# A change to a kernel

A Trainium2 kernel in Tile. Each change is traced through the code before it is run; then its result is given, and at the end why.

## The inputs

From the reference program:

~~~python
D_MODEL = 1024
BATCH = 1
SEQ = 512
DEPTH = 2
N_MIXERS = 2
N_HGRN_LAYERS = (DEPTH + 1) // 2
N_ATTN_LAYERS = DEPTH // 2
HGRN_EXPAND = 128
HGRN_HEADS = D_MODEL // HGRN_EXPAND
HGRN_HEAD_K = HGRN_EXPAND
HGRN_HEAD_V = D_MODEL // HGRN_HEADS
HGRN_CHUNK = 32
ATTN_HEAD_DIM = 64
ATTN_HEADS = D_MODEL // (2 * ATTN_HEAD_DIM)
ATTN_BLOCK = 128
ROPE_THETA = 10000.0
MOE_GROUPS = 4
MOE_EXPERTS_PER_GROUP = 8
MOE_EXPERTS = MOE_GROUPS * MOE_EXPERTS_PER_GROUP
MOE_TOP_K = 2
MOE_FF = D_MODEL // 2
MOE_BLOCK = 256
DEEPNORM_ALPHA = (2 * DEPTH) ** 0.25
DEEPNORM_BETA = (8 * DEPTH) ** -0.25
NORM_EPS = 1e-5
kernel_name = "hybrid_hgrn2_diffattn_hmoe_deepnorm"
_drawn_inputs = setup_inputs
def setup_inputs(seed: int = 0) -> dict:
    key = jax.random.key(seed)
    ks = jax.random.split(key, 24)
    D, F, E = D_MODEL, MOE_FF, MOE_EXPERTS
    nrm = lambda k, shape, s: jax.random.normal(k, shape, jnp.float32) * s
    hgrn_w_in = nrm(ks[6], (N_HGRN_LAYERS, D, 4 * D), D ** -0.5)
    hgrn_w_in = hgrn_w_in.at[:, :, 2 * D:3 * D].multiply(DEEPNORM_BETA)
    attn_w_in = nrm(ks[10], (N_ATTN_LAYERS, D, 3 * D), D ** -0.5)
    attn_w_in = attn_w_in.at[:, :, 2 * D:].multiply(DEEPNORM_BETA)
    return {
        "x": nrm(ks[0], (BATCH, SEQ, D), 1.0),
        "c": nrm(ks[1], (BATCH, D), 1.0),
        "ada_w": nrm(ks[2], (DEPTH, D, 6 * D), 0.5 * D ** -0.5),
        "ada_b": nrm(ks[3], (DEPTH, 6 * D), 0.02),
        "ln_g": 1.0 + nrm(ks[4], (DEPTH, 2, D), 0.02),
        "ln_b": nrm(ks[5], (DEPTH, 2, D), 0.02),
        "hgrn_w_in": hgrn_w_in,
        "hgrn_w_out": nrm(ks[7], (N_HGRN_LAYERS, D, D), DEEPNORM_BETA * D ** -0.5),
        "hgrn_lb": nrm(ks[8], (N_HGRN_LAYERS, HGRN_HEADS * HGRN_HEAD_K), 0.5),
        "hgrn_norm_w": 1.0 + nrm(ks[9], (N_HGRN_LAYERS, HGRN_HEAD_V), 0.02),
        "attn_w_in": attn_w_in,
        "attn_w_out": nrm(ks[11], (N_ATTN_LAYERS, D, D), DEEPNORM_BETA * D ** -0.5),
        "attn_lambda": nrm(ks[12], (N_ATTN_LAYERS, 4, ATTN_HEAD_DIM), 0.1),
        "attn_subln_w": 1.0 + nrm(ks[13], (N_ATTN_LAYERS, 2 * ATTN_HEAD_DIM), 0.02),
        "router_g_w": nrm(ks[14], (DEPTH, D, MOE_GROUPS), D ** -0.5),
        "router_g_b": nrm(ks[15], (DEPTH, MOE_GROUPS), 0.01),
        "router_e_w": nrm(ks[16], (DEPTH, D, E), D ** -0.5),
        "router_e_b": nrm(ks[17], (DEPTH, E), 0.01),
        "moe_w1": nrm(ks[18], (DEPTH, E, D, F), D ** -0.5),
        "moe_w3": nrm(ks[19], (DEPTH, E, D, F), D ** -0.5),
        "moe_w2": nrm(ks[20], (DEPTH, E, F, D), DEEPNORM_BETA * F ** -0.5),
    }
def setup_inputs(seed=0):
    import zlib
    import numpy as np
    out = dict(_drawn_inputs(seed))
    spreads = {}
    factors = {'ada_b': 4.767,
     'hgrn_norm_w': 146.846,
     'attn_lambda': 8.0,
     'attn_subln_w': 110.116,
     'router_g_b': 198.155,
     'router_e_b': 168.593}
    for name, (base, spread) in spreads.items():
        noise = np.random.default_rng([zlib.crc32(name.encode()), seed]).standard_normal(out[name].shape)
        drawn = base * np.exp(spread * noise) if base else spread * noise
        out[name] = __import__('jax').numpy.asarray(drawn.astype(out[name].dtype))
    for name, factor in factors.items():
        out[name] = (out[name] * factor).astype(out[name].dtype)
    return out
~~~

## The kernel

This version passes the check below. Parts that the changes do not touch are left out, as marked.

~~~python
import functools
import math
from contextlib import ExitStack
import concourse.bass as bass
import concourse.tile as tile
from concourse import mybir
from concourse._compat import with_exitstack
F32 = mybir.dt.float32
F32R = mybir.dt.float32r
BF16 = mybir.dt.bfloat16
I32 = mybir.dt.int32
U8 = mybir.dt.uint8
AF = mybir.ActivationFunctionType
OP = mybir.AluOpType
AX = mybir.AxisListType
PSUM = bass.MemoryType.PSUM
DRAM = bass.MemoryType.DRAM
D = 1024
S = 512
P = 128
NT = S // P
ND = D // P
FF = 512
NF = FF // P
NE = 32
NG = 4
NI = 39
NIP = 40
TINY = 16
BIG = 3.0e38
# ... lines 31 to 38 left out
def make_consts(K):
    nc, pool = K.nc, K.consts
    K.ones_f = pool.tile([P, P], F32, name="ones_f")
    nc.vector.memset(K.ones_f, 1.0)
    K.jp = pool.tile([P, P], I32, name="jp")
    nc.gpsimd.iota(K.jp, pattern=[[1, P]], base=0, channel_multiplier=-1)
    K.ident = pool.tile([P, P], F32, name="ident")
    nc.vector.tensor_scalar(K.ident, K.jp, 0.0, None, op0=OP.is_equal)
    K.before = pool.tile([P, P], BF16, name="before")
    nc.vector.tensor_scalar(K.before, K.jp, 0.0, None, op0=OP.is_gt)
    K.ones_b = pool.tile([P, P], BF16, name="ones_b")
    nc.vector.memset(K.ones_b, 1.0)
    K.iota_f = pool.tile([P, P], F32, name="iota_f")
    nc.gpsimd.iota(K.iota_f, pattern=[[1, P]], base=0, channel_multiplier=0,
                   allow_small_or_imprecise_dtypes=True)
    K.iota = pool.tile([P, 2], F32, name="iota_p")
    K.iota_p = K.iota[:, 0:1]
    nc.gpsimd.iota(K.iota_p, pattern=[[0, 1]], base=0, channel_multiplier=1,
                   allow_small_or_imprecise_dtypes=True)
    K.desc = pool.tile([P, NE], F32, name="desc")
    nc.gpsimd.iota(K.desc, pattern=[[-1, NE]], base=NE, channel_multiplier=0,
                   allow_small_or_imprecise_dtypes=True)
    K.tokm = pool.tile([P, 2, NT], F32, name="tokm")
    nc.gpsimd.iota(K.tokm, pattern=[[0, 2], [1, NT]], base=-8, channel_multiplier=0,
                   allow_small_or_imprecise_dtypes=True)
    K.spare = K.iota[:, 1:2]
    nc.vector.tensor_scalar(K.spare, K.iota_p, float(S), None, op0=OP.add)
def rsqrt(*args):
    drain(rsqrt_steps(*args))
def rsqrt_steps(K, pool, out, v, n, table=False):
# ... lines 69 to 74 left out
        nc.vector.tensor_scalar(out.bitcast(I32), v.bitcast(I32), 1, None, op0=OP.logical_shift_right)
        nc.vector.tensor_scalar(out.bitcast(I32), out.bitcast(I32), -1.0, float(0x5F3759DF),
                                op0=OP.mult, op1=OP.add)
    for _ in range(1 if table else 3):
# ... lines 79 to 89 left out
    for _ in range(n):
        K.nc.tensor.matmul(out, K.ident, K.ident, start=True, stop=True)
def weave(main, *others):
    due = [0.0] * len(others)
    for n, _ in enumerate(main):
# ... lines 95 to 100 left out
def drain(*gens):
    for g in gens:
        for _ in g:
            pass
def alternate(*gens):
    live = list(gens)
# ... lines 107 to 112 left out
def drain_of(g):
    drain(g)
# ... lines 115 to 119 left out
class Stream:
    def __init__(self, K, blocks, hi=None, lo=None):
        self.K, self.todo, self.ready = K, [(b, j) for b in blocks for j in range(4)], []
        self.hi, self.lo = hi, lo
        self.raws = []
    def fetch(self, n):
        while len(self.raws) < n and self.todo:
            blk, j = self.todo.pop(0)
            raw = self.K.stage.tile([P, 1024], F32, name="raw", bufs=12)
            self.K.nc.sync.dma_start(raw, blk[:, j * 1024:(j + 1) * 1024])
            self.raws.append((raw, j))
    def ahead(self, n):
        while len(self.ready) < n and (self.raws or self.todo):
            K, nc = self.K, self.K.nc
            self.fetch(1)
            raw, j = self.raws.pop(0)
            if self.hi is None:
                hi = K.wp.tile([P, 2, 512], F32R, name="w_hi", bufs=4)
                lo = K.wp.tile([P, 2, 512], F32R, name="w_lo", bufs=4)
            else:
                hi, lo = self.hi[:, 2 * j:2 * j + 2, :], self.lo[:, 2 * j:2 * j + 2, :]
            raw2 = raw.rearrange("p (k n) -> p k n", k=2)
            nc.scalar.activation(hi, raw2, AF.Copy)
            K.lo_eng.tensor_tensor(lo, raw2, hi.bitcast(F32), OP.subtract)
            self.ready.append((hi, lo))
    def take(self):
        self.ahead(3)
        return self.ready.pop(0)
def wout(K, l):
    K.wout = [Stream(K, [K.w_out[l][h]]) for h in range(2)]
# ... lines 150 to 153 left out
    w.hi, w.lo = (K.wp.tile([P, ND, 512], F32R, name=n) for n in ("hh", "hl"))
# ... lines 155 to 158 left out
def proj(K, st, psum, hh, hl, rows, done, late=False):
# ... lines 160 to 181 left out
def proj_rows(K, st, psum, hh, hl, done):
    nc = K.nc
    st.ahead(4)
    W = [st.ready.pop(0) for _ in range(4)]
# ... lines 186 to 202 left out
        w = K.stage.tile([P, 1024], F32, name="raw", bufs=12)
# ... lines 204 to 231 left out
        w = K.stage.tile([P, 1024], F32, name="raw", bufs=12)
# ... lines 233 to 269 left out
def hgrn(K, pool, psum, st, hh, hl, o):
# ... lines 271 to 284 left out
    def consts():
# ... lines 286 to 326 left out
    def scan(h):
# ... lines 328 to 330 left out
            return psum.tile([P, 4, P], F32, name="sc", bufs=2)
        sc = scores()
# ... lines 333 to 340 left out
        for i in range(9):
            m = 1 << i
            nb = S // (2 * m)
            sc = scores()
# ... lines 345 to 418 left out
    mod = ada(K, psum, "ada", [(0, i, h, float(i == 4), None) for i in (2, 4, 3, 5) for h in range(2)]
              + [(1, i, h, float(i), K.h1s[1] if i else K.h1b[1]) for i in (0, 1) for h in range(2)])
    b0 = block(False, q_done(0))
    K.start = consts
# ... lines 423 to 426 left out
    K.lo_eng = nc.gpsimd
# ... lines 428 to 430 left out
    K.lo_eng = nc.vector
    drain(s)
    K.wsteps = wout(K, 0)
    weave(chain(proj_rows(K, st, psum, hh, hl, g_done(1))), (finish(4, 4), 1.0), (mod, 1.0))
    drain(mod)
    next(K.wsteps)
    load_table(K, AF.Sqrt)
def attn_consts(K):
    nc, pool = K.nc, K.consts
    t = K.stage.tile([P, 1024], F32, name="raw", bufs=12)
    lp, pr = (t[:, i * 256:i * 256 + 256].rearrange("p (a b) -> p a b", a=4) for i in range(2))
# ... lines 442 to 460 left out
    K.attn = nlam, wn, cos, sin, ident_b, causal
def attention(K, pool, psum, st, hh, hl, o):
# ... lines 463 to 466 left out
    T, due = {}, []
    def qk_done(name, half):
        def f(t, ps):
            if t == 0:
                T[name, half] = pool.tile([P, 4, S], F32, name=name, bufs=2)
            dst = T[name, half]
            pv = ps.rearrange("p (m w d) -> p m w d", m=8, w=2)
            tt = K.stage.tile([P, 1024], F32, name="raw", bufs=12)
# ... lines 475 to 481 left out
            def turn():
                tr = psum.tile([P, 4, P], F32, name="tr")
                for h in range(4):
                    nc.tensor.transpose(tr[:, h, :], tf[:, h * P:(h + 1) * P], K.ident)
                nc.scalar.activation(dst[:, :, t * P:(t + 1) * P], tr, AF.Copy)
# ... lines 487 to 492 left out
    def heads(half, units, tags, after):
        qT, kT = T["qT", half], T["kT", half]
        U = {}
        def score(u):
# ... lines 497 to 499 left out
            sc = []
# ... lines 501 to 507 left out
        def probs(u):
            h, t, n, sc = U[u]
            z = pool.tile([P, 10], F32, name="st", bufs=4)
            mx, nm, l, c, cc = (z[:, 2 * j:2 * j + 2] for j in range(5))
            p = K.stage.tile([P, 1024], F32, name="raw", bufs=12).rearrange("p (m n) -> p m n", m=2)
# ... lines 513 to 519 left out
        def mix(u):
# ... lines 521 to 565 left out
        for _ in range(n):
# ... lines 567 to 570 left out
        for _ in steps:
# ... lines 572 to 577 left out
    mod = ada(K, psum, "po", [(1, i, h, float(i == 4), None) for i in (2, 4, 3, 5) for h in range(2)])
    K.scratch = Ctx()
    K.scratch.lng, K.scratch.lnb = (v[1].rearrange("p t n -> p (t n)")[:, j * D:(j + 1) * D] for j in range(2))
    yield proj_rows(K, st, psum, hh, hl, qk_done("qT", 0))
    weave(chain(block(qk_done("kT", 0)), block(v_done(0))), (mod, 0.6), (K.rows, 0.3))
    drain(K.rows)
    s0 = heads(0, [(h, t) for h in range(4) for t in range(NT)], lambda u: ["sc0", "sc1"], {15: finish(0, 0, 4)})
    K.lo_eng = nc.gpsimd
    weave(chain(block(qk_done("qT", 1)), block(qk_done("kT", 1))), (s0, 0.6), (mod, 0.7))
    drain(s0)
    drain(mod)
# ... lines 589 to 592 left out
    weave(turning(proj_rows(K, st, psum, hh, hl, v_done(1))), (s1, 0.9), (f, 1.0))
    weave(s1, (w, 0.8), (f, 1.0))
    load_table(K, AF.Sqrt)
    drain(f)
    K.wsteps = chain(w, finish(1, NT - 1, 1, True))
def row_bcast(K, pool, name, src, t=None):
    t = pool.tile([P, D], F32, name=name) if t is None else t
    K.nc.sync.dma_start(t, src.to_broadcast([P, D]))
    return t
def moments(K, pool, r, bufs=2):
    nc = K.nc
    bs = pool.tile([P, 2, 6], F32, name="bs", bufs=2)
    for h in range(2):
        nc.vector.bn_stats(bs[:, h, :], r[:, h * 512:(h + 1) * 512])
    mv = pool.tile([P, 4], F32, name="mv", bufs=bufs)
    nc.vector.bn_aggr(mv[:, 0:2], bs.rearrange("p a b -> p (a b)"))
    nc.vector.tensor_scalar(mv[:, 1:2], mv[:, 1:2], EPS, None, op0=OP.add)
    return mv
def norm_stats(K, pool, r):
# ... lines 612 to 632 stand in the diff
        lng = row_bcast(K, pool, "lng", ln_g[l, 0:1, :])
        lnb = row_bcast(K, pool, "lnb", ln_b[l, 0:1, :])
        h2 = K.stage.tile([P, D], F32, name="raw", bufs=12)
        nc.gpsimd.tensor_tensor(h2, lnb, A1, OP.mult)
        nc.gpsimd.tensor_tensor(B1, h2, B1, OP.add)
        nc.gpsimd.tensor_tensor(A1, lng, A1, OP.mult)
        for w in (lng, lnb):
            nc.gpsimd.tensor_scalar(w, w, ALPHA, None, op0=OP.mult)
        nc.gpsimd.dma_start(xd[S:S + P, :], lnb)
        lg_ps = psum.tile([P, NT, 64], F32, name="lg_ps")
        O, H = {}, {}
        def transposes(t):
            oh = pool.tile([P, ND, P], F32R, name="oh", bufs=2)
            ol = pool.tile([P, ND, P], F32R, name="ol", bufs=2)
            for half in range(2):
                tp = psum.tile([P, 4, P], F32, name="otp", bufs=2)
                for j in range(4):
                    k = half * 4 + j
                    nc.tensor.transpose(tp[:, j, :], o[:, t, k * P:(k + 1) * P], K.ident)
                c = slice(half * 4, half * 4 + 4)
                nc.scalar.activation(oh[:, c, :], tp, AF.Copy)
                nc.vector.tensor_tensor(ol[:, c, :], tp, oh[:, c, :].bitcast(F32), OP.subtract)
# ... lines 655 to 661 stand in the diff
                W = K.wout[h].ready
                for k in range(ND):
                    hi, lo = W[k // 2]
                    for n, (x, w) in enumerate(((oh, hi), (ol, hi), (oh, lo))):
                        nc.tensor.matmul(y, x[:, k, :], w[:, k % 2, :], start=(k == 0 and n == 0),
                                         stop=(k == ND - 1 and n == 2))
# ... lines 668 to 677 stand in the diff
                nc.vector.scalar_tensor_tensor(h2[:, c], h2[:, c], mv[:, 2:3], B1[:, c], op0=OP.mult, op1=OP.add)
            nc.gpsimd.dma_start(h2d[t * P:(t + 1) * P, :], h2)
            nc.vector.scalar_tensor_tensor(mv[:, 3:4], mv[:, 0:1], -1.0, mv[:, 2:3], op0=OP.mult, op1=OP.mult)
            H[t] = h2
            return mv
        def rows(t, r, xt, mv):
            nc.scalar.activation(xt, r, AF.Identity, bias=mv[:, 3:4], scale=mv[:, 2:3])
            nc.gpsimd.tensor_tensor(xt, xt, lng, OP.mult)
            nc.gpsimd.tensor_tensor(xt, xt, lnb, OP.add)
            nc.gpsimd.dma_start(xd[t * P:(t + 1) * P, :], xt)
        def logits(t):
            h2 = H.pop(t)
            hT = pool.tile([P, ND, P], F32, name="hT")
            for half in range(2):
                tp = psum.tile([P, 4, P], F32, name="otp", bufs=2)
                for j in range(4):
                    k = half * 4 + j
                    nc.tensor.transpose(tp[:, j, :], h2[:, k * P:(k + 1) * P], K.ident)
                if half:
                    nc.vector.tensor_copy(hT[:, 4:8, :], tp)
                else:
                    nc.scalar.activation(hT[:, 0:4, :], tp, AF.Copy)
            for k in range(ND):
                nc.tensor.matmul(lg_ps[:, t, 0:36], hT[:, k, :], wr[:, k, :], start=(k == 0), stop=(k == ND - 1))
        K.lo_eng = nc.vector
        next(K.wsteps, None)
        transposes(0)
        drain(K.wsteps)
# ... lines 706 to 733 stand in the diff
    rc_ps = rt_ps[:, 0:128].rearrange("p (t e) -> p t e", t=NT)
    cnt_ps = rt_ps[:, 128:160]
    tt_ps = rt_ps[0:3, 160:160 + NIP + 8]
    tab_ps = rt_ps[:, 256:256 + 3 * NIP].rearrange("p (a i) -> p a i", a=3)
    def onehot(src, n, m, eq, cand, cm, out):
        nc.vector.tensor_reduce(m, src, AX.X, OP.max)
        nc.vector.tensor_tensor(eq, src, m[:, :, None].to_broadcast([P, NT, n]), OP.is_equal)
        nc.vector.tensor_tensor(cand, eq, K.desc[:, None, NE - n:].to_broadcast([P, NT, n]), OP.mult)
        nc.vector.tensor_reduce(cm, cand, AX.X, OP.max)
        nc.vector.tensor_tensor(out, cand, cm[:, :, None].to_broadcast([P, NT, n]), OP.is_equal)
    gm, cm = tile_(S1, "gm"), tile_(S1, "cm")
    eqg, cg, og, dg = (tile_([P, NT, NG], n) for n in ("eqg", "cg", "og", "dg"))
    onehot(G, NG, gm, eqg, cg, cm, og)
    nc.vector.tensor_scalar(og, og, 1.0, BIG, op0=OP.subtract, op1=OP.mult)
    fold = mp.tile([P, D], F32, name="fold")
    Em, eqe, ce, rc = (fold[:, i * 128:i * 128 + 128].rearrange("p (t e) -> p t e", t=NT) for i in range(4))
    tmp, tmp2 = (fold[:, i * 256:i * 256 + 256].rearrange("p (k t e) -> p k t e", k=2, t=NT) for i in (2, 3))
    nc.vector.tensor_tensor(Em.rearrange("p t (g e) -> p t g e", g=NG),
                            lg[:, :, NG:36].rearrange("p t (g e) -> p t g e", g=NG),
                            og[:, :, :, None].to_broadcast([P, NT, NG, NE // NG]), OP.add)
    M = tile_([P, 2, NT, NE], "M")
    m12 = tile_([P, 2, NT], "m12")
    onehot(Em, NE, m12[:, 0, :], eqe, ce, cm, M[:, 0])
    nc.vector.scalar_tensor_tensor(Em, M[:, 0], -BIG, Em, op0=OP.mult, op1=OP.add)
# ... lines 758 to 772 stand in the diff
    sg, den, ex = tile_(S1, "sg"), tile_(S1, "den"), tile_(S1, "ex")
    wt = tile_([P, 2, NT], "wt")
    A = tile_([P, NA, NIP], "A")
    B = yp.tile([P, NA, P], BF16, name="B", tag="yo0")
    TF = yp.tile([P, NA, 5, NIP], BF16, name="TF", tag="yo1")
    wp = tile_([P, 3, NA], "wp", BF16)
    cs = [tile_([P, 16 + NE], f"cs{i}") for i in range(2)]
# ... lines 780 to 786 stand in the diff
    nc.scalar.activation(ex, ex, AF.Exp)
    load_table(K, AF.Silu)
    v.tensor_scalar(nbv, cnt_ps, 1.0 / 128, 127.0 / 128 - 127.0 / 256, op0=OP.mult, op1=OP.add)
# ... lines 790 to 798 stand in the diff
            v.tensor_scalar(q, q, MAGIC, MAGIC, op0=OP.add, op1=OP.subtract)
# ... lines 800 to 819 stand in the diff
    v.tensor_tensor(tmp2, M, ibase[:, None, None, :].to_broadcast([P, 2, NT, NE]), OP.mult)
    v.tensor_reduce(rb[:, 1], tmp2, AX.X, OP.add)
    v.tensor_tensor(item.rearrange("p (k t) -> p k t", k=2), q, rb[:, 1], OP.add)
    v.tensor_tensor(B, K.iota_f[:, None, :].to_broadcast([P, NA, P]),
                    slot[:, :, None].to_broadcast([P, NA, P]), OP.is_equal)
    v.tensor_tensor(A, K.iota_f[:, None, 0:NIP].to_broadcast([P, NA, NIP]),
                    item[:, :, None].to_broadcast([P, NA, NIP]), OP.is_equal)
    def field(i, f):
        v.tensor_tensor(TF[:, :, i, :], A, f[:, :, None].to_broadcast([P, NA, NIP]), OP.mult)
    flat = "p k t -> p (k t)"
    field(0, K.tokm.rearrange(flat))
# ... lines 831 to 837 stand in the diff
    v.tensor_tensor(sc[2], sc[3], K.iota_f[:, 0:NE], OP.mult)
    v.tensor_reduce(xe, sc[1], AX.X, OP.max)
    v.scalar_tensor_tensor(sc[3], ibase, K.iota_p, sc[3], op0=OP.is_equal, op1=OP.mult)
    v.scalar_tensor_tensor(sc[2], ibase, xe, sc[2], op0=OP.is_equal, op1=OP.mult)
    v.tensor_reduce(tt[:, 1:2], sc[3], AX.X, OP.add)
    v.tensor_scalar(tt[:, 2:3], xe, total, None, op0=OP.is_lt)
    v.tensor_reduce(tt[:, 0:1], sc[2], AX.X, OP.add)
    next(work)
    tok = tile_([P, NIP], "tok")
    v.tensor_scalar(tok, tab_ps[:, 0, :], float(P), 1024.0, op0=OP.mult, op1=OP.add)
    v.tensor_tensor(tok, tok, tab_ps[:, 1, :], OP.add)
    v.tensor_scalar(T.idx_t, tok, K.spare, None, op0=OP.min)
    found()
    nc.tensor.matmul(tt_ps, tt, K.ident[:, 0:NIP + 8], start=True, stop=True)
    w = wt.rearrange(flat)
    for i in range(3):
        v.tensor_copy(wp[:, i, :], w)
        if i < 2:
            v.tensor_tensor(w, w, wp[:, i, :], OP.subtract)
        field(2 + i, wp[:, i, :])
    for i in range(3):
        for j in range(NA):
            nc.tensor.matmul(tab_ps[:, 2, :], B[:, j, :], TF[:, j, 2 + i, :], start=(i == 0 and j == 0),
# ... lines 861 to 867 stand in the diff
    v.tensor_tensor(own, own, sc[0], OP.mult)
    v.tensor_reduce(rem, own, AX.X, OP.add)
    v.scalar_tensor_tensor(rem, K.iota_p, -128.0, rem, op0=OP.mult, op1=OP.add)
    v.tensor_scalar(small[:, 0:1], rem, 64.0, None, op0=OP.is_le)
    v.scalar_tensor_tensor(small[:, 1:2], rem, float(TINY), small[:, 0:1], op0=OP.is_le, op1=OP.add)
    for j, (at, out) in enumerate(((160, T.small), (208, T.rows))):
        sm_ps = rt_ps[0:1, at:at + NIP + 8]
        nc.tensor.matmul(sm_ps, small[:, j:j + 1], K.ident[:, 0:NIP + 8], start=True, stop=True)
# ... lines 876 to 890 stand in the diff
            if more is None:
# ... lines 892 to 901 stand in the diff
        T.tab = rp.tile([3, NIP + 8], I32, name="tab")
        T.small = rp.tile([1, NIP + 8], I32, name="small_i")
        T.rows = rp.tile([1, NIP + 8], I32, name="rows_i")
# ... lines 905 to 912 stand in the diff
        cur = mp.tile([P, 2], I32, name="cur")
        xh = [mp.tile([P, ND, P], F32R, name=f"xh{j}") for j in range(2)]
        xl = [mp.tile([P, ND, P], F32R, name=f"xl{j}") for j in range(2)]
        s = mp.tile([P, FF], F32, name="s")
        g = mp.tile([P, FF], F32, name="g")
        gh = mp.tile([P, NF, P], F32R, name="gh")
        gl = mp.tile([P, NF, P], F32R, name="gl")
        tp = [pp.tile([P, 4, P], F32, name=f"tp{j}") for j in range(2)]
        a1 = pp.tile([P, FF], F32, name="a1")
        a3 = pp.tile([P, FF], F32, name="a3")
        pg = pp.tile([P, NF, P], F32, name="pg")
# ... lines 924 to 933 stand in the diff
        @functools.cache
        def small(i, engines):
            return nc.values_load(T.small[:, i:i + 1], engines=list(engines), min_val=0, max_val=1)
        @functools.cache
        def new(i):
            return (nc.values_load(T.tab[1:2, i:i + 1], engines=acts, min_val=0, max_val=1), load(0, i, NE - 1),
                    load(2, i, 1))
# ... lines 941 to 948 left out
        def rows(i):
            src = cur[0:1, 1:2] if i is None else T.rows[:, i:i + 1]
            return nc.values_load(src, engines=POOL, min_val=0, max_val=2)
        def gather_rows(i, n):
            nc.gpsimd.indirect_dma_start(
                out=xg[i % 2][0:n, :], out_offset=None, in_=h2d,
                in_offset=bass.IndirectOffsetOnAxis(ap=T.idx_t[0:n, i:i + 1], axis=0),
# ... lines 956 to 958 left out
        def turn(i):
            h, lo = xh[i % 2], xl[i % 2]
            for half in range(2):
                for j in range(4):
                    k = half * 4 + j
                    nc.tensor.transpose(tp[half][:, j, :], xg[i % 2][:, k * P:(k + 1) * P], K.ident)
                c = slice(half * 4, half * 4 + 4)
                nc.scalar.activation(h[:, c, :], tp[half], AF.Copy)
                nc.vector.tensor_tensor(lo[:, c, :], tp[half], h[:, c, :].bitcast(F32), OP.subtract)
# ... lines 968 to 972 left out
        def product(sm, out, x, xlo, ks):
            def once(x, w, first=False, last=False):
                for n, k in enumerate(ks):
                    for a, c in out:
                        nc.tensor.matmul(a, x[:, n, :], w[k][:, c:c + 512], start=(first and n == 0),
                                         stop=(last and n == len(ks) - 1))
            once(x, wh, first=True)
            with ExitStack() if sm is None else tc.If(sm == 0):
                once(xlo, wh)
            once(x, wl, last=True)
        def fold(parts):
            for u, a in zip(fs, parts):
                nc.scalar.activation(u, a[64:P, :], AF.Copy)
            for u, a in zip(fs, parts):
                nc.vector.tensor_tensor(a[0:64, :], a[0:64, :], u, OP.add)
        def hidden(i):
            product(small(i, (EN.PE,)), ((a1, 0), (a3, FF)), xh[i % 2], xl[i % 2], range(ND))
        def gate(i):
            with tc.If(small(i, (ACT, DVE)) == 1):
                fold((a1, a3))
            nc.scalar.activation(s, a1, AF.Silu)
            nc.vector.scalar_tensor_tensor(g, s, T.w[:, i:i + 1], a3, op0=OP.mult, op1=OP.mult)
        def gate_t(i):
            for c in range(NF):
                nc.tensor.transpose(pg[:, c, :], g[:, c * P:(c + 1) * P], K.ident)
            nc.scalar.activation(gh, pg, AF.Copy)
            nc.vector.tensor_tensor(gl, pg, gh.bitcast(F32), OP.subtract)
        def down():
            product(None, ((y[0], 0), (y[1], 512)), gh, gl, range(NC1, NCH))
        def put(i, r, idx):
            o = yo[i % 2]
            for h in range(2):
                c = slice(h * 512, (h + 1) * 512)
                nc.vector.tensor_tensor(o[:, c], y[h], g2[:, c], OP.mult)
            part(rows(r), lambda n: nc.gpsimd.indirect_dma_start(
                out=xd, out_offset=bass.IndirectOffsetOnAxis(ap=idx[0:n, :], axis=0),
# ... lines 1009 to 1026 stand in the diff
        def body(i):
            hidden(i)
            gate(i)
            if i + 1 < NI:
                prep(i + 1)
                if i + 2 < NI:
                    gather(i + 2)
            nc.gpsimd.tensor_copy(cur[:, 0:1], T.idx_t[:, i:i + 1])
            nc.gpsimd.tensor_copy(cur[0:1, 1:2], T.rows[:, i:i + 1])
            if i:
                down()
            if i + 1 < NI:
                nw, en, mn = new(i + 1)
                with tc.If(nw == 1):
                    split(first)
                    fetch(en, mn, first)
            if i:
                put(i - 1, i - 1, T.idx_t[:, i - 1:i])
            gate_t(i)
            if i:
                nw, en, mn = new(i)
                with tc.If(nw == 1):
                    split(second)
                    fetch(en, mn, second)
# ... lines 1051 to 1055 left out
        keep_warm(K, T.spare, 20)
# ... lines 1057 to 1059 left out
def kernel_body(ctx, tc, x, cT, ada_w, ada_b, ada_bT, ln_g, ln_b, ln_gT, ln_bT, hgrn_w_in, hgrn_w_out,
                       hgrn_lb, hgrn_norm, attn_w_in, attn_w_out, attn_lambda, attn_subln, router_w, router_b,
# ... lines 1062 to 1064 left out
    K = Ctx()
    K.nc, K.tc = nc, tc
    K.ada_w, K.ada_b = ada_w, ada_b
    K.hgrn_lb, K.hgrn_norm = hgrn_lb, hgrn_norm
    K.attn_lambda, K.attn_subln, K.rope = attn_lambda, attn_subln, rope
    K.w_out = [hgrn_w_out, attn_w_out]
    K.later = []
    K.lo_eng = nc.vector
    K.consts = ctx.enter_context(tc.tile_pool(name="consts", bufs=1))
    K.stage = ctx.enter_context(tc.tile_pool(name="stage", bufs=1))
    dram = ctx.enter_context(tc.tile_pool(name="dram", bufs=1, space=DRAM))
    c = K.consts.tile([P, ND], F32, name="c")
    nc.sync.dma_start(c, cT)
    K.ada_bT = [K.consts.tile([P, 48], F32, name=f"ada_bT{l}") for l in range(2)]
    for l in range(2):
        nc.scalar.dma_start(K.ada_bT[l], ada_bT[l])
    K.dummy = K.consts.tile([P, 2], F32, name="dummy")
    nc.vector.memset(K.dummy, 0.0)
    make_consts(K)
    K.cond = K.consts.tile([P, ND], F32, name="cond")
    nc.scalar.activation(K.cond, c, AF.Sigmoid)
# ... lines 1086 to 1093 stand in the diff
    gT = K.consts.tile([P, 2, ND], F32, name="gT")
    nc.scalar.dma_start(gT[:, 0, :], ln_gT)
    nc.scalar.dma_start(gT[:, 1, :], ln_bT)
    lg = [K.consts.tile([P, NT, 36], F32, name="lg") for l in range(2)]
    K.mod = [dram.tile([6, D], F32, name=f"mod{l}") for l in range(2)]
    xd = [dram.tile([S + P, D], F32, name=f"xd{l}") for l in range(2)]
    x1d = dram.tile([S, D], F32, name="x1d")
    h2d = [dram.tile([S, D], F32, name=f"h2d{l}") for l in range(2)]
    def fill0(psum, st, hh, hl, o, b0):
        a, b = K.h1s[0], K.h1b[0]
        def turn(k):
            tp = psum.tile([P, S], F32, name="sc", bufs=2)
            for t in range(NT):
                nc.tensor.transpose(tp[:, t * P:(t + 1) * P], o[:, t, k * P:(k + 1) * P], K.ident)
            h = K.ap.tile([P, S], F32, name="ada_acc", bufs=2)
            nc.scalar.activation(h, tp, AF.Identity, bias=b[:, k:k + 1], scale=a[:, k:k + 1])
            nc.scalar.activation(hh[:, k, :], h, AF.Copy)
            nc.vector.tensor_tensor(hl[:, k, :], h, hh[:, k, :].bitcast(F32), OP.subtract)
        def columns(half):
            return alternate(ada(K, psum, "ada", [(0, 1, half, 1.0, a)]),
                             ada_cols_pe(K, psum, "po", 0, 0, half, b, 0.0))
        def rows(half):
            c = slice(half * 512, half * 512 + 512)
            for t in range(NT):
                nc.sync.dma_start(o[:, t, c], x[t * P:(t + 1) * P, c])
        drain(columns(0))
        rows(0)
        st.ahead(1)
        K.lo_eng = nc.gpsimd
        second = columns(1)
        for k in range(4):
            turn(k)
            if k:
                next(b0), next(b0)
                next(second), next(second)
        K.lo_eng = nc.vector
        rows(1)
        drain(second)
        for k in range(4, 8):
            turn(k)
        K.start()
    def fill1(psum, st, hh, hl, o, b0):
        with tc.tile_pool(name="xin1", bufs=1) as xp:
# ... lines 1137 to 1141 left out
            R = {}
            def rows(t):
                r = K.stage.tile([P, D], F32, name="raw", bufs=12)
                nc.sync.dma_start(r, xd[0][t * P:(t + 1) * P, :])
                R[t] = r
            def stats(t):
                mv = norm_stats(K, xp, R[t])
                nc.vector.scalar_tensor_tensor(mv[:, 3:4], mv[:, 0:1], -1.0, mv[:, 2:3], op0=OP.mult, op1=OP.mult)
                R[t] = R[t], mv
            def norm(t):
                r, mv = R.pop(t)
                nc.scalar.activation(o[:, t, :], r, AF.Identity, bias=mv[:, 3:4], scale=mv[:, 2:3])
            def turn(t):
                c = slice(t * P, (t + 1) * P)
                for half in range(2):
                    tp = psum.tile([P, 4, P], F32, name=f"sc{half}")
                    h = K.ap.tile([P, 4, P], F32, name="aT", bufs=2)
                    for j in range(4):
                        k = 4 * half + j
                        nc.tensor.transpose(tp[:, j, :], o[:, t, k * P:(k + 1) * P], K.ident)
                    for j in range(4):
                        k = 4 * half + j
                        if j < 2:
                            nc.scalar.activation(h[:, j, :], tp[:, j, :], AF.Identity, bias=b[:, k:k + 1],
                                                 scale=a[:, k:k + 1])
                        else:
                            nc.vector.tensor_scalar(h[:, j, :], tp[:, j, :], a[:, k:k + 1], b[:, k:k + 1],
                                                    op0=OP.mult, op1=OP.add)
                    ks = slice(4 * half, 4 * half + 4)
                    nc.scalar.activation(hh[:, ks, c], h, AF.Copy)
                    nc.vector.tensor_tensor(hl[:, ks, c], h, hh[:, ks, c].bitcast(F32), OP.subtract)
            K.lo_eng = nc.gpsimd
            st.ahead(2)
            rows(0)
            st.fetch(1)
            rows(1)
            st.fetch(2)
            rows(2)
# ... lines 1180 to 1189 stand in the diff
                    stats(t + 2)
                next(b0)
                if t + 1 < NT:
                    turn(t + 1)
                if t + 2 < NT:
                    norm(t + 2)
                next(b0)
            drain(b0)
        lng = row_bcast(K, None, None, ln_g[0, 1:2, :], K.scratch.lng)
        lnb = row_bcast(K, None, None, ln_b[0, 1:2, :], K.scratch.lnb)
        def rows():
            for t in range(NT):
                x1 = K.stage.tile([P, D], F32, name="raw", bufs=12)
                nc.gpsimd.tensor_tensor(x1, o[:, t, :], lng, OP.mult)
                yield
                nc.gpsimd.tensor_tensor(x1, x1, lnb, OP.add)
                nc.gpsimd.dma_start(x1d[t * P:(t + 1) * P, :], x1)
                yield
        K.rows = rows()
# ... lines 1209 to 1235 stand in the diff
        load_table(K, AF.Sqrt)
        lng = row_bcast(K, None, None, ln_g[1, 1:2, :], K.stage.tile([P, D], F32, name="raw", bufs=12))
        lnb = row_bcast(K, None, None, ln_b[1, 1:2, :], K.stage.tile([P, D], F32, name="raw", bufs=12))
        R = [K.stage.tile([P, D], F32, name="raw", bufs=12) for _ in range(NT)]
        for t, r in enumerate(R):
            nc.sync.dma_start(r, xd[1][t * P:(t + 1) * P, :])
        M = [None] * NT
        def finish(t):
            r, mv = R[t], M[t]
            rsqrt(K, fp, mv[:, 2:3], mv[:, 1:2], 1, True)
            if t < NT // 2:
                nc.vector.scalar_tensor_tensor(mv[:, 3:4], mv[:, 0:1], -1.0, mv[:, 2:3], op0=OP.mult, op1=OP.mult)
                nc.scalar.activation(r, r, AF.Identity, bias=mv[:, 3:4], scale=mv[:, 2:3])
                nc.gpsimd.tensor_tensor(r, r, lng, OP.mult)
                nc.gpsimd.tensor_tensor(r, r, lnb, OP.add)
            else:
                nc.vector.scalar_tensor_tensor(r, r, mv[:, 0:1], lng, op0=OP.subtract, op1=OP.mult)
                nc.vector.scalar_tensor_tensor(r, r, mv[:, 2:3], lnb, op0=OP.mult, op1=OP.add)
                nc.sync.dma_start(out[t * P:(t + 1) * P, :], r)
        for t, r in enumerate(R):
            M[t] = moments(K, fp, r, NT)
# ... lines 1257 to 1300 left out
def kernel(**inputs):
# ... lines 1302 to 1308 left out
    for name, a in _arrange(inputs).items():
        arrays[f"in_{name}_dram"] = a
        args.append(nc.dram_tensor(f"in_{name}_dram", a.shape, _mybir.dt.from_np(a.dtype), kind="ExternalInput").ap())
    dt = _mybir.dt.from_np(_np.dtype("float32"))
    args.append(nc.dram_tensor("out_0_dram", (S, D), dt, kind="ExternalOutput").ap())
# ... lines 1314 to 1317 left out
~~~

## The check

Each version is built for the chip and then run in the instruction-level simulator with its race detector on. The run must end, and the outputs must be finite and agree with the reference within bounds. A version can fail by a data race, a semaphore race, a deadlock, NaN or inf, wrong values, a read of memory that it has not written, or a refusal by the build. The simulator fills memory that was never written with NaN and refuses most reads of bytes that still belong to an earlier tile. Tile gives a tile its slot at its first write; tiles of one tag take their slots in the order in which the code first writes them, while other ready work may be reordered; a deadlock over slots is found when the kernel is built.

## Change 1, to the kernel above

~~~diff
--- before.py
+++ after.py
@@ -612,21 +612,26 @@
     mv = moments(K, pool, r)
     rsqrt(K, pool, mv[:, 2:3], mv[:, 1:2], 1, True)
     return mv
-def first_expert(K, pool, lg, br):
+def first_experts(K, pool, lg, br):
     nc = K.nc
-    f = pool.tile([1, 80], F32, name="first_f")
-    g, og, m = f[:, 0:36], f[:, 36:40], f[:, 76:77]
-    e = f[:, 40:72]
+    f = pool.tile([1, 112], F32, name="first_f")
+    g, og, m = f[:, 0:36], f[:, 36:40], f[:, 104:105]
+    e, cand = f[:, 40:72], f[:, 72:104]
+    desc = K.desc[0:1, :]
     nc.vector.tensor_tensor(g, lg, br, OP.add)
     nc.vector.tensor_reduce(m, g[:, 0:NG], AX.X, OP.max)
     nc.vector.tensor_scalar(og, g[:, 0:NG], m, -BIG, op0=OP.is_lt, op1=OP.mult)
     nc.vector.tensor_tensor(e.rearrange("p (g e) -> p g e", g=NG), g[:, NG:].rearrange("p (g e) -> p g e", g=NG),
                             og[:, :, None].to_broadcast([1, NG, NE // NG]), OP.add)
-    nc.vector.tensor_reduce(m, e, AX.X, OP.max)
-    nc.vector.scalar_tensor_tensor(e, e, m, K.desc[0:1, :], op0=OP.is_ge, op1=OP.mult)
-    nc.vector.tensor_reduce(K.first_f, e, AX.X, OP.max)
+    for i in range(2):
+        if i:
+            nc.vector.tensor_scalar(cand, desc, K.first_f[:, 0:1], -BIG, op0=OP.is_equal, op1=OP.mult)
+            nc.vector.tensor_tensor(e, e, cand, OP.add)
+        nc.vector.tensor_reduce(m, e, AX.X, OP.max)
+        nc.vector.scalar_tensor_tensor(cand, e, m, desc, op0=OP.is_ge, op1=OP.mult)
+        nc.vector.tensor_reduce(K.first_f[:, i:i + 1], cand, AX.X, OP.max)
     nc.vector.tensor_scalar(K.first_i, K.first_f, -1.0, float(NE), op0=OP.mult, op1=OP.add)
-def mix_out(K, l, o, xsrc, ln_g, ln_b, wr, br, lg, h2d, xd, first):
+def mix_out(K, l, o, xsrc, ln_g, ln_b, wr, br, lg, h2d, xd, W):
     nc, tc = K.nc, K.tc
     with tc.tile_pool(name=f"mo{l}", bufs=1) as pool, tc.tile_pool(name=f"mop{l}", bufs=1, space=PSUM) as psum:
         g1, A1, B1 = (row_bcast(K, pool, n, K.mod[l][i:i + 1, :]) for n, i in (("g1", 2), ("A1", 4), ("B1", 3)))
@@ -655,7 +660,7 @@
             O[t] = (oh, ol)
         def product(t):
             oh, ol = O.pop(t)
-            xt, r = (K.stage.tile([P, D], F32, name="raw", bufs=12) for _ in range(2))
+            xt, r, h2 = (K.stage.tile([P, D], F32, name="raw", bufs=12) for _ in range(3))
             nc.sync.dma_start(xt, xsrc[t * P:(t + 1) * P, :])
             for h in range(2):
                 y = psum.tile([P, 512], F32, name=f"oy{h}")
@@ -668,10 +673,9 @@
                 c = slice(h * 512, (h + 1) * 512)
                 nc.vector.tensor_tensor(r[:, c], y, g1[:, c], OP.mult)
                 nc.vector.scalar_tensor_tensor(r[:, c], xt[:, c], ALPHA, r[:, c], op0=OP.mult, op1=OP.add)
-            return r, xt
-        def norm(t, r, xt):
+            return r, xt, h2
+        def norm(t, r, h2):
             mv = norm_stats(K, pool, r)
-            h2 = K.stage.tile([P, D], F32, name="raw", bufs=12)
             for h in range(2):
                 c = slice(h * 512, (h + 1) * 512)
                 nc.vector.scalar_tensor_tensor(h2[:, c], r[:, c], mv[:, 0:1], A1[:, c], op0=OP.subtract, op1=OP.mult)
@@ -706,28 +710,34 @@
         for t in range(NT):
             if t + 1 < NT:
                 transposes(t + 1)
-            r, xt = product(t)
+            r, xt, h2 = product(t)
+            if t + 1 == NT:
+                nc.vector.memset(h2[:, 0:1], 0.0)
+                W.first()
             if t:
                 logits(t - 1)
             if t == 1:
-                first_expert(K, pool, lg_ps[0:1, 0, 0:36], br[0:1, :])
+                first_experts(K, pool, lg_ps[0:1, 0, 0:36], br[0:1, :])
             if t == 2:
-                nc.tensor.matmul(lg_ps[:, 0, 40:41], K.ones_f[0:1, :], K.first_f, start=True, stop=True)
-                nc.vector.tensor_copy(K.firsts, lg_ps[:, 0, 40:41])
-            mv = norm(t, r, xt)
+                nc.tensor.matmul(lg_ps[:, 0, 40:42], K.ones_f[0:1, :], K.first_f, start=True, stop=True)
+                nc.vector.tensor_copy(K.firsts, lg_ps[:, 0, 40:42])
+            if t + 1 == NT:
+                W.split(range(0, 2), lambda j: True)
+            mv = norm(t, r, h2)
             if t + 1 < NT:
                 rows(t, r, xt, mv)
-        first()
+        W.split(range(2, 4), lambda j: True)
         logits(NT - 1)
         rows(t, r, xt, mv)
         load_table(K, AF.Exp)
         nc.vector.tensor_tensor(lg, lg_ps[:, :, 0:36], br[:, None, :].to_broadcast([P, NT, 36]), OP.add)
-def moe_route(K, T, l, lg, mp, yp, rp, early, found, work):
+        W.split(range(4, 8), lambda j: True)
+def moe_route(K, T, l, lg, mp, yp, rp, found, work):
     nc = K.nc
     def tile_(shape, name, dt=F32, tag=None):
         return mp.tile(shape, dt, name=name, tag=tag or f"r_{name}")
     G = lg[:, :, 0:NG]
-    isfirst = tile_([P, NE], "isfirst")
+    isfirst, forced = tile_([P, NE], "isfirst"), tile_([P, NE], "forced")
     S1 = [P, NT]
     rt_ps = rp.tile([P, 512], F32, name="rt_ps")
     T.spare = rt_ps[:, 384:512]
@@ -758,15 +768,16 @@
     onehot(Em, NE, m12[:, 1, :], eqe, ce, cm, M[:, 1])
     M12 = tile_([P, NT, NE], "M12", BF16)
     nc.vector.tensor_tensor(M12, M[:, 0], M[:, 1], OP.add)
-    nc.vector.tensor_scalar(isfirst, K.desc, K.firsts, None, op0=OP.is_equal)
+    nc.vector.tensor_scalar(isfirst, K.desc, K.firsts[:, 0:1], None, op0=OP.is_equal)
+    nc.vector.scalar_tensor_tensor(forced, K.desc, K.firsts[:, 1:2], isfirst, op0=OP.is_equal, op1=OP.add)
     for t in range(NT):
         nc.tensor.matmul(cnt_ps, K.ones_b, M12[:, t, :], start=(t == 0), stop=(t == NT - 1))
     nc.tensor.matmul(rc_ps, K.before, M12, start=True, stop=False)
     for t in range(1, NT):
         nc.tensor.matmul(rc_ps[:, t:, :], K.ones_b, M12[:, 0:NT - t, :], start=False, stop=(t == NT - 1))
     NA = 2 * NT
-    nbv, ibase, iend, notfirst = (tile_([P, NE], n) for n in ("nbv", "ibase", "iend", "notfirst"))
-    xe, n1, total = (tile_([P, 1], n) for n in ("xe", "n1", "total"))
+    nbv, ibase, iend, others, start = (tile_([P, NE], n) for n in ("nbv", "ibase", "iend", "others", "start"))
+    xe, n1, n12, total = (tile_([P, 1], n) for n in ("xe", "n1", "n12", "total"))
     sc = [tile_([P, NE], f"sc{i}") for i in range(5)]
     rb, q = tile_([P, 2, 2, NT], "rb"), tile_([P, 2, NT], "q")
     slot, item = tile_([P, NA], "slot"), tile_([P, NA], "item")
@@ -780,7 +791,7 @@
     v = nc.vector
     for c in cs:
         v.memset(c[:, 0:16], 0.0)
-    v.tensor_scalar(notfirst, isfirst, -1.0, 1.0, op0=OP.mult, op1=OP.add)
+    v.tensor_scalar(others, forced, -1.0, 1.0, op0=OP.mult, op1=OP.add)
     v.tensor_tensor(dg, G, gm[:, :, None].to_broadcast([P, NT, NG]), OP.subtract)
     v.tensor_tensor(ex, m12[:, 1, :], m12[:, 0, :], OP.subtract)
     nc.scalar.activation(dg, dg, AF.Exp)
@@ -790,9 +801,9 @@
     v.tensor_copy(rc, rc_ps)
     v.tensor_scalar(cs[0][:, 16:], nbv, MAGIC, MAGIC, op0=OP.add, op1=OP.subtract)
     v.tensor_tensor(tmp, M, rc[:, None].to_broadcast([P, 2, NT, NE]), OP.mult)
-    v.tensor_tensor(nbv, cs[0][:, 16:], isfirst, OP.max)
+    v.tensor_tensor(nbv, cs[0][:, 16:], forced, OP.max)
     v.tensor_reduce(rb[:, 0], tmp, AX.X, OP.add)
-    v.tensor_tensor(cs[0][:, 16:], nbv, notfirst, OP.mult)
+    v.tensor_tensor(cs[0][:, 16:], nbv, others, OP.mult)
     v.tensor_scalar(q, rb[:, 0], 1.0 / 128, -127.0 / 256, op0=OP.mult, op1=OP.add)
     def fill(s):
         if s == 1:
@@ -800,20 +811,24 @@
         elif s == 2:
             v.scalar_tensor_tensor(slot.rearrange("p (k t) -> p k t", k=2), q, -128.0, rb[:, 0],
                                    op0=OP.mult, op1=OP.add)
+            v.tensor_tensor(sc[4], nbv, forced, OP.mult)
         elif s == 4:
-            v.tensor_tensor(sc[4], nbv, isfirst, OP.mult)
+            v.tensor_tensor(sc[3], nbv, isfirst, OP.mult)
+            v.tensor_reduce(n12, sc[4], AX.X, OP.add)
         elif s == 8:
-            v.tensor_reduce(n1, sc[4], AX.X, OP.max)
+            v.tensor_reduce(n1, sc[3], AX.X, OP.max)
+            v.tensor_reduce(sg, dg, AX.X, OP.add)
         else:
-            v.tensor_reduce(sg, dg, AX.X, OP.add)
+            v.tensor_tensor(n1, n1, n12, OP.subtract)
+            v.tensor_scalar(start, isfirst, n1, n12, op0=OP.mult, op1=OP.add)
     a = 0
     for s in (1, 2, 4, 8, 16):
         v.tensor_tensor(cs[1 - a][:, 16:], cs[a][:, 16:], cs[a][:, 16 - s:16 + NE - s], OP.add)
         a = 1 - a
         fill(s)
-    v.tensor_tensor(iend, cs[a][:, 16:], notfirst, OP.mult)
+    v.tensor_tensor(iend, cs[a][:, 16:], others, OP.mult)
     v.scalar_tensor_tensor(den, ex, 1.0, sg, op0=OP.add, op1=OP.mult)
-    v.tensor_scalar(iend, iend, n1, None, op0=OP.add)
+    v.tensor_tensor(iend, iend, start, OP.add)
     v.reciprocal(wt[:, 0, :], den)
     v.tensor_tensor(ibase, iend, nbv, OP.subtract)
     v.tensor_tensor(wt[:, 1, :], wt[:, 0, :], ex, OP.mult)
@@ -831,7 +846,7 @@
     v.tensor_scalar(TF[:, :, 1, :], A, K.iota_p, None, op0=OP.mult)
     for j in range(NA):
         nc.tensor.matmul(tab_ps[:, 0:2, :], B[:, j, :], TF[:, j, 0:2, :], start=(j == 0), stop=(j == NA - 1))
-    v.tensor_tensor(total, cs[a][:, 15 + NE:16 + NE], n1, OP.add)
+    v.tensor_tensor(total, cs[a][:, 15 + NE:16 + NE], n12, OP.add)
     v.tensor_scalar(sc[3], nbv, 1.0, None, op0=OP.min)
     tt, rem, small, own = tile_([P, 3], "tt"), tile_([P, 1], "rem"), tile_([P, 2], "small"), tile_([P, NE], "own")
     v.scalar_tensor_tensor(sc[1], ibase, K.iota_p, iend, op0=OP.is_le, op1=OP.mult)
@@ -861,7 +876,6 @@
                              stop=(i == 2 and j == NA - 1))
     v.tensor_copy(T.tab, tt_ps)
     v.tensor_copy(T.n, total[0:1, :])
-    known = early()
     v.scalar_tensor_tensor(sc[0], ibase, 128.0, cnt_ps, op0=OP.mult, op1=OP.add)
     v.tensor_scalar(own, ibase, K.iota_p, None, op0=OP.is_le)
     v.scalar_tensor_tensor(own, iend, K.iota_p, own, op0=OP.is_gt, op1=OP.mult)
@@ -876,15 +890,24 @@
         v.tensor_copy(out, sm_ps)
     v.tensor_copy(T.w, tab_ps[:, 2, :])
     next(work), next(work), next(work)
-    return known
 class MoeWeights:
     n1, n = 8, 12
     def __init__(self, K, blob):
         self.K, self.blob = K, blob
     def first(self):
-        self.raw = [self.K.stage.tile([P, 1024], F32, name="raw", bufs=12) for _ in range(self.n)]
-        e = self.K.nc.sync.value_load(self.K.first_i, min_val=0, max_val=NE - 1)
-        self.fetch(e, None, range(self.n))
+        K = self.K
+        self.raw = [K.stage.tile([P, 1024], F32, name="raw", bufs=12) for _ in range(self.n)]
+        self.e = [K.nc.sync.value_load(K.first_i[:, i:i + 1], min_val=0, max_val=NE - 1) for i in range(2)]
+        self.fetch(self.e[0], None, range(self.n))
+        parts = []
+        for big, small in (("hh", "w_hi"), ("hl", "w_lo")):
+            t = K.wp.tile([P, ND, 512], F32R, name=big).rearrange("p k n -> p (k n)")
+            u = [K.wp.tile([P, 2, 512], F32R, name=small, bufs=4).rearrange("p k n -> p (k n)") for _ in range(4)]
+            parts.append([t[:, j * 1024:(j + 1) * 1024] for j in range(4)] + u)
+        self.wh, self.wl = parts
+    def rest(self, pool):
+        self.wh += [pool.tile([P, 1024], F32R, name=f"wh{j}") for j in range(self.n1, self.n)]
+        self.wl += [pool.tile([P, 1024], F32R, name=f"wl{j}") for j in range(self.n1, self.n)]
     def fetch(self, e, more, chunks):
         for j in chunks:
             src = self.blob[bass.ds(e, 1), :, j * 1024:(j + 1) * 1024].rearrange("o p n -> (o p) n")
@@ -892,10 +915,16 @@
                 self.K.nc.sync.dma_start(self.raw[j], src)
             else:
                 self.K.nc.sync.dma_start(self.raw[j], src, cond=(more == 1))
+    def split(self, chunks, pool=lambda j: j % 3 == 2):
+        nc = self.K.nc
+        for j in chunks:
+            nc.scalar.activation(self.wh[j], self.raw[j], AF.Copy)
+            (nc.gpsimd if pool(j) else nc.vector).tensor_tensor(self.wl[j], self.raw[j], self.wh[j].bitcast(F32),
+                                                                OP.subtract)
 def moe(K, l, W, lg, h2d, xd, g2):
     nc, tc = K.nc, K.tc
     NC1, NCH = W.n1, W.n
-    raw, fetch = W.raw, W.fetch
+    fetch, split = W.fetch, W.split
     T = Ctx()
     with tc.tile_pool(name=f"my{l}", bufs=1) as yp, tc.tile_pool(name=f"mr{l}", bufs=1) as rp, tc.tile_pool(name=f"mx{l}", bufs=1) as mp, \
             tc.tile_pool(name=f"mxp{l}", bufs=1, space=PSUM) as pp:
@@ -905,8 +934,8 @@
         T.n = rp.tile([1, 1], I32, name="nitems")
         T.idx_t = rp.tile([P, NIP], I32, name="idx_t")
         T.w = rp.tile([P, NIP], F32, name="w_it")
-        wh = [mp.tile([P, 1024], F32R, name=f"wh{j}") for j in range(NCH)]
-        wl = [mp.tile([P, 1024], F32R, name=f"wl{j}") for j in range(NCH)]
+        W.rest(mp)
+        wh, wl = W.wh, W.wl
         xg = [mp.tile([P, D], F32, name=f"xg{j}") for j in range(2)]
         for x in xg:
             nc.gpsimd.memset(x, 0.0)
@@ -924,10 +953,6 @@
         y = [pp.tile([P, 512], F32, name=f"y{h}") for h in range(2)]
         def load(r, i, hi):
             return nc.sync.value_load(T.tab[r:r + 1, i:i + 1], min_val=0, max_val=hi)
-        def split(chunks, pool=lambda j: j % 3 == 2):
-            for j in chunks:
-                nc.scalar.activation(wh[j], raw[j], AF.Copy)
-                (nc.gpsimd if pool(j) else nc.vector).tensor_tensor(wl[j], raw[j], wh[j].bitcast(F32), OP.subtract)
         EN = mybir.EngineType
         PE, ACT, DVE, POOL = [EN.PE], EN.Activation, EN.DVE, [EN.Pool]
         acts = [ACT, DVE, EN.SP, EN.Pool]
@@ -1009,18 +1034,20 @@
                 in_=o[0:n, :], in_offset=None, bounds_check=S + P - 1, oob_is_err=True, compute_op=OP.add),
                 (P, 64, TINY))
         first, second = range(0, NC1), range(NC1, NCH)
-        def early():
-            return load(0, 0, NE - 1), load(2, 0, 1)
         def found():
             gather_rows(0, P)
-        split(range(0, 5), lambda j: True)
-        e1, m1 = moe_route(K, T, l, lg, rp, yp, pp, early, found,
-                           (split([j], lambda j: j > 9) for j in range(5, NCH)))
+        def rest():
+            for j in second:
+                split([j], lambda j: True)
+                fetch(W.e[1], None, [j])
+                yield
+        fetch(W.e[1], None, first)
+        work = rest()
+        moe_route(K, T, l, lg, rp, yp, pp, found, work)
+        drain(work)
         fold_t = rp.tile([P, D], F32, name="fold")
         fs = [fold_t[0:64, j * 512:(j + 1) * 512] for j in range(2)]
         yo = [yp.tile([P, D], F32, name=f"yo{j}") for j in range(2)]
-        split(range(9, NCH), lambda j: j == 11)
-        fetch(e1, m1, range(NCH))
         prep(0)
         n = nc.values_load(T.n[0:1, 0:1], min_val=8, max_val=NI)
         gather(1)
@@ -1086,8 +1113,8 @@
     nc.vector.tensor_tensor(K.cond, K.cond, c, OP.mult)
     wr = [K.consts.tile([P, ND, 36], F32, name="wr") for l in range(2)]
     br = [K.consts.tile([P, 36], F32, name="br") for l in range(2)]
-    first = K.consts.tile([P, 3], F32, name="first")
-    K.first_f, K.first_i, K.firsts = first[0:1, 0:1], first[0:1, 1:2].bitcast(I32), first[:, 2:3]
+    first = K.consts.tile([P, 6], F32, name="first")
+    K.first_f, K.first_i, K.firsts = first[0:1, 0:2], first[0:1, 2:4].bitcast(I32), first[:, 4:6]
     K.h1s = [K.consts.tile([P, ND], F32, name=f"h1s{l}") for l in range(2)]
     K.h1b = [K.consts.tile([P, ND], F32, name=f"h1b{l}") for l in range(2)]
     g2 = [K.consts.tile([P, D], F32, name="g2") for l in range(2)]
@@ -1180,10 +1207,10 @@
             rows(3)
             stats(0)
             norm(0)
+            stats(1)
+            turn(0)
             next(b0)
             K.lo_eng = nc.vector
-            stats(1)
-            turn(0)
             norm(1)
             for t in range(NT):
                 if t + 2 < NT:
@@ -1209,27 +1236,28 @@
     blocks = [[hgrn_w_in[i] for i in (0, 2, 4, 1, 3, 5, 6, 7)], [attn_w_in[i] for i in (0, 2, 4, 1, 3, 5)]]
     def layer(l):
         M = MoeWeights(K, blob[l])
-        with tc.tile_pool(name=f"lp{l}", bufs=1) as lp, tc.tile_pool(name=f"wp{l}", bufs=1) as wp:
+        with tc.tile_pool(name=f"wp{l}", bufs=1) as wp:
             K.wp = wp
-            o = lp.tile([P, NT, D], F32, name="o")
-            st = Stream(K, blocks[l])
             hh = wp.tile([P, ND, S], F32R, name="hh")
             hl = wp.tile([P, ND, S], F32R, name="hl")
-            with tc.tile_pool(name=f"mix{l}", bufs=1) as pool, \
-                    tc.tile_pool(name=f"mixp{l}", bufs=1, space=PSUM) as psum:
-                K.ap = pool
-                g = (attention if l else hgrn)(K, pool, psum, st, hh, hl, o)
-                b0 = next(g)
-                if l:
-                    fill1(psum, st, hh, hl, o, b0)
-                else:
-                    fill0(psum, st, hh, hl, o, b0)
-                nc.sync.dma_start(wr[l], router_w[l])
-                nc.sync.dma_start(br[l], router_b[l:l + 1, :].to_broadcast([P, 36]))
-                drain(g)
-                row_bcast(K, None, None, K.mod[l][5:6, :], g2[l])
-            mix_out(K, l, o, x1d if l else x, ln_g, ln_b, wr[l], br[l], lg[l], h2d[l], xd[l], M.first)
-        moe(K, l, M, lg[l], h2d[l], xd[l], g2[l])
+            with tc.tile_pool(name=f"lp{l}", bufs=1) as lp:
+                o = lp.tile([P, NT, D], F32, name="o")
+                st = Stream(K, blocks[l])
+                with tc.tile_pool(name=f"mix{l}", bufs=1) as pool, \
+                        tc.tile_pool(name=f"mixp{l}", bufs=1, space=PSUM) as psum:
+                    K.ap = pool
+                    g = (attention if l else hgrn)(K, pool, psum, st, hh, hl, o)
+                    b0 = next(g)
+                    if l:
+                        fill1(psum, st, hh, hl, o, b0)
+                    else:
+                        fill0(psum, st, hh, hl, o, b0)
+                    nc.sync.dma_start(wr[l], router_w[l])
+                    nc.sync.dma_start(br[l], router_b[l:l + 1, :].to_broadcast([P, 36]))
+                    drain(g)
+                    row_bcast(K, None, None, K.mod[l][5:6, :], g2[l])
+                mix_out(K, l, o, x1d if l else x, ln_g, ln_b, wr[l], br[l], lg[l], h2d[l], xd[l], M)
+            moe(K, l, M, lg[l], h2d[l], xd[l], g2[l])
     layer(0)
     layer(1)
     with tc.tile_pool(name="fin", bufs=1) as fp:
~~~

### Trace

1. The hunks, in order.
- `first_experts`: a [1,112] scratch, with two passes writing `K.first_f[:, 0:2]` and `K.first_i`.
- `mix_out`: takes `W`. `product` makes three `raw` tiles. At t=3 there is a memset of `h2`, then `W.first()`, with `W.split` for chunks 0-1, 2-3 and 4-7. The broadcast of firsts becomes two columns, 40:42.
- `moe_route`: `forced`, `others`, `start` and `n12`. The forced pair goes first in the item order, and `early` is gone.
- `MoeWeights`: two registers in `self.e`. `wh`/`wl` come from wp tags `hh`, `hl`, `w_hi`, `w_lo`, plus four of each from `mp`; `split` moves here.
- `moe`: prefetches expert `W.e[1]`, and `rest()` replaces the work generator.
- `first` grows to [P,6].
- `fill1`: `stats(1)` and `turn(0)` move before the first `next(b0)`.
- `layer`: wp becomes the outer pool and encloses `moe`.

2. Scratch layout: g 0:36, og 36:40, e 40:72, cand 72:104, m 104:105; all inside 112 and disjoint. Pass 0 gives desc of the best expert. Pass 1 adds `(desc == first_f0) * -BIG` to e. Can this overflow to inf? The chosen expert lies in the unmasked group, so only its small value receives -3e38. Masked experts get a zero added to about -3e38. All stay finite. The second max is the best other expert of the group. `cand` is written before each read. `K.first_i` = 32 - desc for both columns.

3. The `first` tile: columns 0:2 float, 2:4 int, 4:6 on all partitions. The matmul at t=2 reads only `K.first_f`, partition 0, written at t=1. Does its start=True upset `lg_ps`? `lg_ps` is one bank (4·64·4 = 1024 bytes). logits(1) finished its group earlier on PE and logits(2) is issued at t=3, so no group is open; per the Trainium skill's PSUM page only bits are cleared, not data. Columns 40:42 lie outside 0:36.

4. The `raw` slots: can twelve tiles of `W.first()` deadlock in a 12-slot tag? When they are requested, the tiles still needing later code are xt3, r3, h2_3, and h2_2 (read by logits(2) just after). xt3 and r3 are written in `product`; h2_3 is first written by `nc.vector.memset(h2[:, 0:1], 0.0)`, before `W.first()`. So h2_3 takes its slot ahead of raw[0]. Eight slots remain, freed by work earlier in the code: rows(0..2), logits(0..1) and the DRAM writes. raw[0..7] take them. The splits before rows(3) need only raw[0..3], and the last one in `mix_out` needs raw[4..7]. raw[8] needs logits(2), and raw[9..11] need norm(3), logits(3) and rows(3), none of which waits on SP for a fetch beyond raw[0..3]: xt3's load was queued before, and the h2d and xd writes go through gpsimd. No cycle forms. No later `raw` tile is requested in `mix_out` or `moe` in the printed lines.

5. The memset writes one column of h2_3; norm(3) then writes both halves on DVE before logits reads it. For t<3, h2 is first written in norm, before the next product's xt. The order of first writes holds.

6. Who owns wp tags when split writes? `hh`/`hl` were last the wout hi/lo buffers and `w_hi`/`w_lo` the other wout stream; their last reader is the matmuls of product(3), issued before `W.split(range(0, 2), ...)`. New tiles of `w_hi` are made in order 4..7 and written in that order. `K.wp.tile([P, ND, 512], F32R, name=big)` flattened is 4096 wide, cut into four 1024 chunks; a `w_hi` tile flattens to 1024. `hidden` slices `w[k][:, c:c+512]` with c 0 or 512, which fits. wp stays open through `moe`, so the tiles are valid there.

7. Space during `moe`: 64 KiB (8 chunks × 2 × 4 KiB) leaves mp, and wp's printed tags hold 2·16 + 8·4 = 64 KiB. Net change in the printed lines is `forced`, `start` and `n12`: a few hundred bytes. Totals depend on tiles in omitted lines and cannot be formed. In `mix_out` the only growth is 128 bytes of `first_f`.

8. The generator: does `next(work)` run out? `rest()` yields for j=8,9,10,11, four times. `moe_route` has one `next(work)` after tt[:,0:1] and three at the end: four. The old code then began at `split(range(9, NCH)...`, having taken 5..8, which also counts four. `drain(work)` ends the generator.

9. Weight buffers: `fetch(W.e[1], None, first)` overwrites raw[0..7], already read by the splits in `mix_out`. In `rest`, each raw[j] for 8..11 is split before it is refilled. Tile tracks these reads and writes on the same tiles. Before item 0, wh/wl hold expert 0 of the pair and raw the second expert, all twelve chunks. At the first new item the body splits `first`, and on the next trip `second`; the removed `early` loads of tab[0,0] and tab[2,0] are replaced by the known second expert, which is always present as nbv ≥ forced.

10. Item order: at s=2 sc[4] = nbv·forced, at s=4 sc[3] = nbv·isfirst and n12 is the sum, at s=8 n1 is the max, at s=16 n1 becomes n1-n12 and start = isfirst·n1+n12. With n1=2 and n12=3: first start 2, all others 3. cs excludes forced experts, and `iend = cs*others + start` gives 2 for the first, 3 for the second, 3+cs elsewhere. ibase is then 0, 2, 3+... The scan and `total = cs[last] + n12` agree. sc[3] is rewritten only afterwards by `min(nbv, 1)`. For p in the first, xe=2, and the expert with ibase 2 and nonzero blocks is the second, so the table matches what raw holds. Empty experts have sc[3]=0.

11. `sg` moves to s=8, still before `den`. Adding forced does not raise counts when token 0 truly picks both experts: same logits plus the same br, same choice by desc. NI=39 holds.

12. `fill1`: turn(0) reads `o[:, 0]`, written by norm(0), and needs psum tags sc0/sc1. It now comes before b0's first step; that only puts the hh/hl writes earlier. stats(1) reads R[1], loaded by rows(1), before norm(1) pops it.

13. GpSimd splits touch SBUF only, with all operands from partition 0. `value_load` takes two SP registers, one kept until `rest`; the printed lines show no conflict.

14. Forecast: the riskiest new access is the twelve-tile `raw` request before norm(3); the memset of h2 closes it, with eight free slots covering the splits. No printed line yields a failure; space in omitted lines is the residual risk.

Verdict before the run: it passes the check (chance of passing: 83 in 100).

### Result

The version passed the check.

## Why change 1 passed

A near version deadlocked:

~~~text
DeadlockException: Deadlock detected!
Tile raw_3176 (needed by I-3206, InstDMACopy from kernel.py::914) is waiting for a slot of tag 'raw' (without tag= or offset=, a tile's tag is its name) of pool 'stage' (bufs=12); all of that tag's slots are held by raw_3108, raw_3109, raw_3166, raw_3167, raw_3168, raw_3169, raw_3170, raw_3171, raw_3172, raw_3173, raw_3174, raw_3175.
If the tiles on a line above must be live at the same time, raise bufs= for their tag or give some of them another tag.
  line 1341, in kernel: with _tile.TileContext(nc) as tc:
~~~

From that version to this one:

~~~diff
--- before.py
+++ after.py
@@ -713,4 +713,5 @@
             r, xt, h2 = product(t)
             if t + 1 == NT:
+                nc.vector.memset(h2[:, 0:1], 0.0)
                 W.first()
             if t:
~~~

The place most easily broken is the `raw` tag, `bufs=12`. `W.first()` requests twelve `raw` tiles that stay live into `moe`, since `fetch(W.e[1], ...)` refills the same tiles. All twelve slots must therefore be freed, those of t=3 included.

Rule, as stated under "The check": a slot is given at first write, and one tag's first writes keep code order. `nc.vector.memset(h2[:, 0:1], 0.0)` is the first write of the last h2, so h2 takes its slot ahead of the twelve. norm(3) can then write h2, and r, xt and h2 are all released for the last fetches.

In the near version the first write of h2 came in norm, behind all twelve. The message fits: ten consecutive tiles, `raw_3166` to `raw_3175`, are likely raw[0..9]; `raw_3108` and `raw_3109` are likely xt and r of t=3. The eleventh, `raw_3176`, waits for one of them. r cannot be released before norm reads it, norm must write h2, and the slot for h2 comes after raw[11]. That closes the cycle. The message does not name h2 or norm; the pairing follows from the code. Tile found it while building, so no program existed.

On a chip. No chip run of this version is shown, and a pass in the simulator leaves that open.

The trace in hindsight. The forecast was right. Step 4 decided it: xt3, r3, h2_3 and h2_2 hold four slots, eight remain, raw[8] waits for logits(2) and raw[9..11] for norm(3), logits(3) and rows(3). The near run bears this out: with h2_3 not seated and h2_2 gone, ten fetch tiles were seated and the eleventh stuck.

Step 7's space doubt rested on left-out lines; the pass settles it for the build. Step 12 rested on the left-out b0 code; the simulator pass shows no fault there.

To carry over. When a change makes a batch of long-lived tiles of a shared tag be written earlier, list every tile of that tag whose first write now falls behind the batch, and check that none of them is needed to free a slot the batch waits for.
